# A change to a kernel

A Trainium2 kernel in raw Bass. Each change is traced through the code before it is run; then its result is given, and at the end why.

## The inputs

From the reference program:

~~~python
D_MODEL = 1024
BATCH = 1
SEQ = 512
DEPTH = 2
CHUNK = 64
Q_BLOCK = 128
N_MEM = 256
EPS = 1e-6
DA_HEADS = 4
DA_DIM = 64
DA_VDIM = 2 * DA_DIM
SB_HEADS = 4
SB_DIM = 64
MLA_HEADS = 4
MLA_NOPE = 64
MLA_ROPE = 32
MLA_V = 64
MLA_Q_RANK = 256
MLA_KV_RANK = 128
ROPE_THETA = 10000.0
NUM_BUCKETS = 32
MAX_DISTANCE = 128
MEM_HEADS = 4
MEM_DIM = 64
D_FF = 4 * D_MODEL
MIX_WIDTH = DA_HEADS * DA_VDIM + SB_HEADS * SB_DIM + MLA_HEADS * MLA_V
IN_SIZES = (DA_HEADS * 2 * DA_DIM, DA_HEADS * 2 * DA_DIM, DA_HEADS * DA_VDIM,
            SB_HEADS * SB_DIM, SB_HEADS * SB_DIM, SB_HEADS * SB_DIM,
            MLA_Q_RANK, MLA_KV_RANK, MLA_ROPE)
IN_COLS = sum(IN_SIZES)
HEAD_DIM = 64
N_MIXERS = 2
A_Q_HEADS = 16
A_KV_HEADS = 4
A_HALF_WINDOW = 128
B_GROUPS = ((128, 1), (512, 4), (2048, 16))
B_Q_HEADS = 8
B_KV_HEADS = 2
D_FF_2 = -(-8 * D_MODEL // (3 * 256)) * 256
A_QKV = (A_Q_HEADS + 2 * A_KV_HEADS) * HEAD_DIM
A_OUT = A_Q_HEADS * HEAD_DIM
N_B_LAYERS = DEPTH // 2
def setup_inputs(seed=0):
    out = dict(first_inputs(seed))
    for name, value in second_inputs(seed + 1).items():
        if name != "x":
            out[name + "_2"] = value
    return out
def setup_inputs(seed=0):
    import zlib
    import numpy as np
    out = dict(_drawn_inputs(seed))
    spreads = {}
    factors = {'mix_norm_g': 3.663,
     'da_q_norm_g': 8.0,
     'da_k_norm_g': 8.0,
     'da_subln_g': 8.0,
     'sb_out_g': 7.999,
     'mla_cq_norm_g': 8.0,
     'mla_ckv_norm_g': 6.316,
     'mla_q_norm_g': 8.0,
     'mla_k_norm_g': 8.0,
     'mla_out_g': 8.0,
     'memx_norm_g': 8.0,
     'mem_norm_g': 8.0,
     'mem_q_norm_g': 8.0,
     'mem_k_norm_g': 8.0,
     'ffn_norm_g': 3.57,
     'norm_mix_2': 6.577,
     'norm_ffn_2': 3.848,
     'a_sink_2': 8.0}
    for name, (base, spread) in spreads.items():
        noise = np.random.default_rng([zlib.crc32(name.encode()), seed]).standard_normal(out[name].shape)
        drawn = base * np.exp(spread * noise) if base else spread * noise
        out[name] = jnp.asarray(drawn.astype(out[name].dtype))
    for name, factor in factors.items():
        out[name] = (out[name] * factor).astype(out[name].dtype)
    return out
~~~

## The kernel

This version passes the check below. Parts that the changes do not touch are left out, as marked.

~~~python
import math
from contextlib import ExitStack
import numpy as np
import concourse.bass as bass
from concourse import mybir
F32 = mybir.dt.float32
F32R = mybir.dt.float32r
ACT = mybir.ActivationFunctionType
ALU = mybir.AluOpType
AX = mybir.AxisListType
P = 128
D = 1024
S = 512
KT = D // P
QT = S // P
# ... lines 16 to 21 left out
HD = 64
# ... lines 23 to 28 left out
FF_CHUNKS = D_FF // 256
# ... lines 30 to 40 left out
PN_LAYER = PN_FF + 2 * FF_CHUNKS
# ... lines 42 to 44 left out
G_IN, G_UQ, G_OUT, G_MQ, G_MO, G_FF = 3, 25, 32, 40, 42, 50
G_LAYER = G_FF + 2 * FF_CHUNKS
G_A = LAYERS * G_LAYER
G_B = G_A + 28 + 4 * FF2_CHUNKS
F_MIX = 25
F_LAYER = F_MIX + 8 * FF_CHUNKS
# ... lines 51 to 53 left out
ST_LAYER = 2
# ... lines 55 to 62 left out
BANKS = 4
SLOTS = 3
C_ID, C_ONE, C_NTRI, C_NONE, C_SBM, C_SBN, C_RECT = [P * i for i in range(7)]
C_EPS = C_RECT + P
# ... lines 67 to 173 left out
        self.left_act = sem("left_act")
        self.left_dve = sem("left_dve")
        self.g_tile = sem("g_tile")
        self.g_evac = sem("g_evac")
        self.f_tile = sem("f_tile")
# ... lines 179 to 207 left out
        self.bias = sem("wa_bias")
# ... lines 209 to 223 left out
        self.kv_ss = sem("mx_kv_ss")
        self.kv_rt = sem("mx_kv_rt")
        self.kv_r = sem("mx_kv_r")
# ... lines 227 to 285 left out
        self.dg = sem("me_dg")
# ... lines 287 to 293 left out
        self.hi = sem("raw_hi")
        self.lo = sem("raw_lo")
# ... lines 296 to 315 left out
        self.dg = sem(kind + "_dg")
# ... lines 317 to 324 left out
def build(nc, t, out):
    with ExitStack() as ctx:
# ... lines 327 to 332 left out
        HF = nc.alloc_sbuf_tensor_at("HF", [P, 2 * KT, S], F32, offset=h_at)
# ... lines 334 to 337 left out
        PROJ = sb("PROJ", [P, 18, S])
        PROJR = nc.alloc_sbuf_tensor_at("PROJR", [P, 18, S], F32R, offset=proj_at)
# ... lines 340 to 350 left out
        ATTR = nc.alloc_sbuf_tensor_at("ATTR", [P, 2560], F32R, offset=att_at)
        PTS = sb("PTS", [P, 2, S])
        SQ = sb("SQ", [P, 2, S])
        rs_at = nc.sbuf_base
        RS = sb("RS", [P, 2, S])
# ... lines 356 to 361 left out
        C = sb("C", [P, C_ALL])
# ... lines 363 to 366 left out
        SM = sb("SM", [P, 54])
# ... lines 368 to 373 left out
        PS = ctx.enter_context(nc.psum_tensor("PS", [P, 8, S], F32))
# ... lines 375 to 379 left out
        da = Attention(sem, "da", 0, split=False)
        mix = Mix(sem)
# ... lines 382 to 385 left out
        ident, ones = C[:, C_ID:C_ID + P], C[:, C_ONE:C_ONE + P]
# ... lines 387 to 389 left out
        eps = C[:, C_EPS:C_EPS + 1]
# ... lines 391 to 393 left out
        q_nope, q_rope, k_rope = PROJ[:, 4:6, :], PROJ[:, 6, :], PROJ[:, 7, :]
# ... lines 395 to 397 left out
        cq_lo = ATTR[:, 1536:2560].rearrange("p (t n) -> p t n", t=2)
        sq_kv = RS[:, 1, :]
        sq_cq = SQ
        sq_ya = PROJ[:, 4, :], PROJ[:, 5, :], PROJ[:, 6, :], HF[:, 7, :]
        sq_ml = [PTS[:, 0, :], PTS[:, 1, :]] + [HF[:, 13, :], HF[:, 14, :], HF[:, 15, :], HF[:, 5, :]]
        kv_root = SM[:, 0:QT]
# ... lines 404 to 423 left out
        TN_YA, TN_ML, TN_YB, TN_YC = range(4)
        TN_SQ = (0, 4, 9, 11, 12, 13)
        fed_bank = lambda n: 5 if n in (21, 22) else 6 + n % 2
# ... lines 427 to 530 left out
        def enter(eng, k):
            eng.wait_ge(s.left_pe, k)
            eng.wait_ge(s.left_act, k)
            eng.wait_ge(s.left_dve, k)
            apart(eng)
        @block.sync
        def _(sp):
# ... lines 538 to 610 left out
            def swiglu(l, first):
                def up(b, at, f0):
                    panel(b, at, KT, 256, t["ffn_w_in_2"][l, :, bass.ds(f0, 256)])
                b0 = first % 2
                for j in range(2):
                    up((b0 + j) % 2, first + j, j * D_FF2)
                with sp.Fori(0, (FF2_CHUNKS - 1) // 2) as c2:
                    for e in range(2):
                        at = c2 * 6 + (first + 2 + 3 * e)
                        for j in range(2):
                            up((b0 + e + j) % 2, at + j, c2 * 512 + ((e + 1) * 256 + j * D_FF2))
# ... lines 622 to 630 left out
            for x, pair in enumerate(DIL_PANELS):
                b, at = (PN_B + x) % 2, PN_B + x
                if pair is None:
# ... lines 634 to 654 left out
        def _(pool):
# ... lines 656 to 683 left out
                pool.tensor_scalar(y, y, gain, 1.0, ALU.mult, ALU.mult).then_inc(s.m_hi, 1)
                pool.wait_ge(s.m_hi, KT + 2 * i + 2)
                pool.tensor_tensor(mem_half(1, 1, i), y, mem_half(1, 0, i).bitcast(F32), ALU.subtract).then_inc(s.m_lo, 1)
            for L in range(LAYERS):
                pb = L * PN_LAYER
                for n in range(PN_IN + 8):
                    split(pb + n)
                for n in range(PN_IN + 8, PN_OUT):
# ... lines 692 to 698 stand in the diff
                for x, y in enumerate((q_rope, k_rope)):
                    pool.wait_ge(s.f_tile, L * F_LAYER + 5 + x + 1)
                    pool.tensor_tensor(y, y, cos, ALU.mult).then_inc(mix.cos, 1)
                for n in range(PN_OUT + 1, PN_LAYER):
                    split(pb + n)
                    i = (n - PN_FF) // 2 - 1
                    if L == 0 and (n - PN_FF) % 2 and 0 <= i < KT:
# ... lines 706 to 709 left out
            for h in range(A_Q):
                pool.tensor_scalar(win_bias(h), near, nsl_a[:, h, :], None, ALU.mult).then_inc(wa.bias, 1)
# ... lines 712 to 725 left out
        def _(pe):
# ... lines 727 to 729 left out
            def panel_t(b, at, tiles, g, bank0=0, n=S, tile_sem=None, evac=None, act=None, between=None):
                tile_sem, evac = tile_sem or s.g_tile, evac or s.g_evac
                act = act or (lambda k, lo: (Hl if lo else Hh)[:, k, 0:n])
                begin(at)
                first = True
                for j, (ks, m) in enumerate(tiles):
                    bank = PS[0:m, bank0 + j % BANKS, 0:n]
                    pe.wait_ge(evac, g + (j + 1))
                    for i, (col, k) in enumerate(ks):
                        end = i == len(ks) - 1
# ... lines 740 to 781 left out
            def fill_s(bank, toks, n, ks, w, act_k, tokens, begun):
                for q, i in enumerate(toks):
                    o = PS[:, bank, q * n:q * n + n]
                    for c, k in enumerate(ks):
                        hi, lo = tokens(Hh, act_k(k), i), tokens(Hl, act_k(k), i)
                        whi, wlo = w(WH, k), w(WL, k)
                        oo = o if len(whi.shape) == 2 else o.rearrange("p (h c) -> p h c", h=whi.shape[1])
                        ins = mm(oo, lo, whi, start=c == 0, stop=False)
                        if begun and q == 0 and c == 0:
# ... lines 791 to 853 left out
            def transpose_p(a, at, u, kts):
                pe.wait_ge(a.dg, at)
# ... lines 856 to 913 left out
            for L in range(LAYERS):
                pb, gb, st, nb, nn = L * PN_LAYER, L * G_LAYER, L * ST_LAYER, L * 8, L * 2
# ... lines 916 to 919 left out
                pe.wait_ge(s.g_evac, gb + 3)
                for i in range(MT):
                    for k in range(KT):
                        hi, lo = (mem_half(L, x, k)[:, P * i:P * i + P] for x in range(2))
# ... lines 924 to 940 left out
                pe.wait_ge(s.g_evac, BANKS + gb + G_IN)
                panel_t(1, pb + (PN_IN + 1), two_tiles(), g + 2, 2)
                pe.wait_ge(me.k_r, L + 1)
                for j in range(2):
                    for c in range(MT):
                        for hh in range(2):
                            a = 32 * c + 2 * j + hh
                            ins = mm(PS[HD * hh:HD * hh + HD, 7, 256 * j + P * c:256 * j + P * c + P],
                                     ident[0:HD, a:a + 1].to_broadcast([HD, HD]), memk_root, start=True, stop=True)
# ... lines 950 to 952 left out
                head_sums(da, L * 8, 0, 1)
# ... lines 954 to 960 left out
                head_sums(da, L * 8, 1, 1)
                values(0, 1)
                pe.wait_ge(s.hri, L + 1)
                head_spread(da, 0, range(4, 8))
                begin(pb + (PN_IN + 5))
                values(1, 0)
                pe.wait_ge(da.qk, L * 8 + 4)
                head_spread(da, 1, range(4, 8))
                values(1, 1)
                def dense_steps():
# ... lines 971 to 990 left out
                    for i in range(QT):
# ... lines 992 to 994 left out
                        for k in range(KT):
                            hi, lo, c = plain_tokens(Hh, k, i), plain_tokens(Hl, k, i), slice(k * 256, k * 256 + 256)
                            ins = mm(bank, lo, WH[0][:, c], start=k == 0, stop=False)
                            if i == 0 and k == 0:
                                ins.then_inc(s.panels_begun, 1)
                            mm(bank, hi, WL[0][:, c], start=False, stop=False)
                            ins = mm(bank, hi, WH[0][:, c], start=False, stop=k == KT - 1)
# ... lines 1002 to 1004 left out
                def scores(u):
                    h, i = divmod(u, QT)
                    n = causal(i)
                    if u == 0:
                        pe.wait_ge(da.qk, L * 8 + 8)
                    if u < 2:
                        pe.wait_ge(s.g_evac, BANKS + g + 11 + u)
                    if u >= 2:
                        pe.wait_ge(da.dg, L * 16 + u - 1)
                    for m in range(2):
                        r = slice(HD * m, HD * m + HD)
                        mm(PS[:, 2 * m + u % 2, 0:n], PROJ[r, h, P * i:P * i + P], PROJ[r, DA_HEADS + h, 0:n],
                           start=True, stop=True).then_inc(da.s, 1)
                def pt(u):
                    i = u % QT
                    pe.wait_ge(da.dg, L * 16 + u + 1)
                    if u:
                        pe.wait_ge(da.pc, L * 16 + u)
                    for c in range(i + 1):
                        p0 = S * (u % SLOTS) + c * P
                        ins = pe.transpose(PS[:, 4, c * P:c * P + P], ATT[:, p0:p0 + P], ident)
                    ins.then_inc(da.pt, 1)
                def pv(u):
                    h, i = divmod(u, QT)
                    pe.wait_ge(da.pc, L * 16 + (u + 1))
                    if i == 0 and h:
                        pe.wait_ge(da.y, L * DA_HEADS + h)
                    for c in range(i + 1):
                        ins = mm(PS[:, 5, P * i:P * i + P], dav[:, c, h * P:h * P + P], PTS[:, u % 2, c * P:c * P + P],
                                 start=c == 0, stop=c == i)
                    if i == QT - 1:
                        ins.then_inc(da.o, 1)
                b = (pb + PN_UQ) % 2
                fb, tn, gu = L * F_LAYER, L * 5, gb + G_UQ
                def token_sums(n, bank, parts, more=False):
                    for x, (sel, sq) in enumerate(parts):
                        pe.wait_ge(mix.sq, L * 13 + TN_SQ[n] + min(x + 1, TN_SQ[n + 1] - TN_SQ[n]))
# ... lines 1042 to 1060 stand in the diff
                    if u == 0:
                        pe.wait_ge(da.qk, L * 8 + 7)
                        next(dense)
                    if u < n_units:
                        scores(u)
                    for x in steps[1 if u == 0 else 0:len(steps) // 2]:
                        next(dense)
                    if u >= 2:
                        pt(u - 2)
                    if u == n_units:
                        begin(pb + PN_UQ)
                    if u >= n_units:
                        up_query(u - n_units)
                    for x in steps[len(steps) // 2:]:
# ... lines 1075 to 1083 stand in the diff
                    pe.wait_ge(s.f_evac, fb + n + (4 if n == 22 else 3))
                    return PS[:, fed_bank(n), :]
                def token_spread(bank, n, row, wide=HD):
                    for c in range(QT):
                        for x in range(P // wide):
                            a = 32 * c + row + x
# ... lines 1090 to 1106 stand in the diff
                token_spread(feed(3), TN_YA, 4, P)
                for j in range(2):
                    pe.wait_ge(s.g_evac, gu + BANKS)
                    fill_s((5 + j) % BANKS, (2 * j, 2 * j + 1), 256, [0],
                           lambda W, k: W[b][:, 1024:1280],
                           lambda k: 4, plain_tokens, False)
                token_spread(feed(4), TN_YA, 6, P)
                def sb_scores(tp):
                    it = L * 2 + tp
                    order = (0, 2), (1, 0), (0, 0), (1, 1), (0, 1), (1, 2), (0, 3), (1, 3)
                    for x, (hh, j) in enumerate(order):
                        r = slice(HD * hh, HD * hh + HD)
                        if x == 5:
# ... lines 1120 to 1157 left out
                def out_steps():
                    for i in range(KT):
# ... lines 1160 to 1163 left out
                        bank = feed(OUT_FEED[i])
                        for k in range(4):
# ... lines 1166 to 1172 left out
                            if k == 3:
                                ins.then_inc(s.f_tile, 1)
# ... lines 1175 to 1179 left out
                pe.wait_ge(s.g_evac, gu + 7 + BANKS)
                pe.wait_ge(mix.rt, tn + TN_YA + 1)
# ... lines 1182 to 1184 left out
                token_sums(TN_ML, 5, [(sums_lhs(0, False), sq_ml[0]), (sums_lhs(1, False), sq_ml[1]), (quart(0), sq_ml[2]),
                                      (quart(1), sq_ml[3]), (sums_lhs(2, False), sq_ml[4]), (sums_lhs(3, False), sq_ml[5]),
                                      (C[:, C_CQ:C_CQ + 32], sq_cq[:, 0, :]), (C[:, C_CQ:C_CQ + 32], sq_cq[:, 1, :])]).then_inc(mix.ss, 1)
                for x, y in enumerate((q_rope, k_rope)):
                    mm(feed(5 + x), ROT[:, :], y, start=True, stop=True).then_inc(s.f_tile, 1)
# ... lines 1190 to 1196 left out
                pe.wait_ge(mix.r, tn + TN_ML + 1)
                for x in range(4):
                    token_spread(feed(11 + x), TN_ML, 2 * x)
                for x in range(2):
                    token_spread(feed(15 + x), TN_ML, 4 * x, MLA_ROPE)
# ... lines 1202 to 1257 left out
                for u in range(2 * QT):
                    if u + 2 < 2 * QT:
                        scores(u + 2)
                    if u in (2, 3):
                        pe.wait_ge(mix.r, tn + TN_YB + 1)
# ... lines 1263 to 1270 left out
                begun = []
# ... lines 1272 to 1289 left out
                pe.wait_ge(mix.r, tn + TN_YC + 1)
# ... lines 1291 to 1293 left out
                pe.wait_ge(mix.rt, tn + TN_YC + 1)
                for k in (4, 5):
                    output(4, k)
                pe.wait_ge(mix.r, tn + TN_YC + 2)
# ... lines 1298 to 1399 left out
                def up(c):
                    hidden_t(1, pb + 2 * c + PN_FF - 1, 2 * (c % 2), s.ulo, L * 32 + c * 2 - 2,
                             (lambda: norm_spread(nn + 1)) if c == 1 else None)
# ... lines 1403 to 1457 left out
            def swiglu(first, g0, f0, u0, norm, between=None):
                b0 = first % 2
                def up(c, e, b, at):
                    hidden_t(b, at, 0, s.r32, c * 2 + (u0 - 66))
                    hidden_t((b + 1) % 2, at + 1, 2, s.ulo, c * 2 + u0)
# ... lines 1463 to 1606 left out
            def dense_steps():
                b = (PN_B + 4) % 2
                begin(PN_B + 4)
                for x in range(4):
# ... lines 1611 to 1613 left out
                    for k in range(KT):
                        hi, lo, c = plain_tokens(Hh, k, x), plain_tokens(Hl, k, x), slice(k * 256, k * 256 + 256)
# ... lines 1616 to 1792 left out
            for i in range(QT - 1):
                pe.transpose(PS[:, 4 + i, 3 * P:S], PROJ[:, KT - 1, P * i:P * i + P], ident).then_inc(s.f_tile, 1)
# ... lines 1795 to 1797 left out
            ins.then_inc(s.f_tile, 1)
        @block.scalar
        def _(act):
# ... lines 1801 to 1808 left out
            def norm_root(b, sums=7):
                act.wait_ge(s.nsum, b + KT)
                f(RS[:, 0, 0:P], PS[:, sums, 0:P], ACT.Sqrt, scale=1.0 / D, bias=eps).then_inc(s.nrs, 1)
# ... lines 1812 to 1818 left out
            def norm_roots(b, tiles, src, width):
# ... lines 1820 to 1822 left out
                f(RS[:, 0, 0:P], PS[:, 7, 0:P], ACT.Sqrt, scale=1.0 / width, bias=eps).then_inc(s.nrs, 1)
            def norm_high(b, tiles, dst=0, shift=None, order=lambda x: x):
                for i in range(tiles):
# ... lines 1826 to 1828 left out
                    else:
                        f(Hh[:, dst + i, :], order(h32[:, i % 3, :]), ACT.Identity, bias=shift(i)).then_inc(s.nhi, 1)
# ... lines 1831 to 1844 left out
            def head_roots(a, stage, tiles, width=HD):
                act.wait_ge(a.ss, (stage + 1) * tiles // 4)
                at = 3 * (stage + a.turn)
                f(PS[:, 7, :], PS[:, 7, :], ACT.Sqrt, scale=1.0 / width, bias=eps).then_inc(s.hr, 1)
# ... lines 1849 to 1854 left out
            def exp_unit(a, at, u, n):
                act.wait_ge(a.nm, at)
                b, p0 = u % SLOTS, S * (u % SLOTS)
                f(ATT[:, p0:p0 + n], PS[:, b, 0:n], ACT.Exp, bias=nmx(b), accum_out=lsum(b)).then_inc(a.e, 1)
# ... lines 1859 to 1888 left out
            f(SM[:, SM_MR:SM_MR + MT], SM[:, SM_MS:SM_MS + MT], ACT.Sqrt, scale=1.0 / D, bias=eps).then_inc(s.su_act, 1)
            act.wait_ge(s.su_pc, 1)
            f(SM[:, SM_C:SM_C + KT], PA[:, 104:112], ACT.Silu)
            for i in range(KT):
                act.wait_ge(s.su_tr, i + 1)
                f(mem_half(0, 0, i), PS[:, i % BANKS, 0:N_MEM], ACT.Copy, scale=pa1[:, G_MEM, 0, i, :]).then_inc(s.m_hi, 1)
            root_next()
            for i in range(1, KT, 2):
# ... lines 1897 to 1901 left out
                if i == 1:
                    act.dma_start(scratch.rearrange("m (c r) j -> (m c) r j", c=16),
                                  ATT[:, 0:REL].rearrange("p (r j) -> p r j", r=1).to_broadcast([P, 8, REL])).then_inc(s.skew_out, 16)
# ... lines 1905 to 1908 left out
            f(NSINK[:, :, :], SINK[:, :, :], ACT.Copy, scale=-1.0).then_inc(s.nsink, 1)
# ... lines 1910 to 1915 left out
            act.drain().then_inc(s.left_act, 1)
            for L in range(LAYERS):
                gb, st, nb, nn = L * G_LAYER, L * ST_LAYER, L * 8, L * 2
                enter(act, st + 1)
# ... lines 1920 to 1922 left out
                for j in range(2):
                    copy_fill(MEMK[:, j, :], j, gb + j, n=N_MEM)
                    act.wait_ge(s.g_evac, BANKS + gb + j + 1)
# ... lines 1926 to 1932 left out
                f(memk_root, PS[0:HD, 3, 0:P], ACT.Sqrt, scale=1.0 / HD, bias=eps[0:HD, :]).then_inc(me.k_rt, 1)
                copy_fill(MEMV[:, :, :], 2, gb + 2)
                g = gb + G_IN
                for x in range(8):
                    copy_fill(PROJ[:, x, :], x % BANKS, g + x)
                    act.wait_ge(s.g_evac, BANKS + g + x + 1)
                    head_square(da, L * 8, x, PROJ[:, x, :])
                head_roots(da, L, 8)
# ... lines 1941 to 1945 left out
                def take_dense(x):
                    bank = 6 + x % 2
                    if x < 2:
                        act.wait_ge(s.g_tile, g + 12 + x + 1)
                        f(sq_cq[:, x, :], PS[:, bank, :], ACT.Square)
                        f(PROJR[:, 12 + x, :], PS[:, bank, :], ACT.Copy, scale=PC[:, K_CQ0 + x, L, :]).then_inc(mix.cq_hi, 1)
                    elif x == 2:
                        act.wait_ge(s.g_evac, BANKS + g + 14)
                        act.wait_ge(s.g_tile, g + 15)
                        f(sq_kv, PS[:, bank, :], ACT.Square)
                        f(PROJ[:, 14, :], PS[:, bank, :], ACT.Copy).then_inc(s.g_evac, 1)
                    elif x in (4, 5):
                        act.wait_ge(s.g_tile, g + 12 + x + 1)
                        f(PROJ[:, 4 + x, :], PS[:, bank, :], ACT.Copy, scale=HD ** -0.5).then_inc(s.g_evac, 1)
# ... lines 1960 to 1964 left out
                for u in range(n_units + 2):
                    if u == n_units + 1:
                        root_next()
                    if u < n_units:
                        n = causal(u % QT)
                        y, z = ATT[:, S * (u % SLOTS):S * (u % SLOTS) + n], PS[:, 2 + u % 2, 0:n]
                        for m in range(2):
                            act.wait_ge(da.m, L * 32 + (2 * u + m + 1))
                            f(z if m else y, z if m else y, ACT.Exp, scale=-1.0, bias=nmx(u % 2, 2)[:, m:m + 1],
                              accum_out=lsum(u % 2, 2)[:, m:m + 1]).then_inc(da.e, 1)
                    if u >= 2:
                        n = causal((u - 2) % QT)
                        act.wait_ge(da.pt, L * 16 + (u - 1))
                        f(PTS[:, u % 2, 0:n], PS[:, 4, 0:n], ACT.Copy).then_inc(da.pc, 1)
                    for x in da_dense(u) if u < n_units else ():
                        take_dense(x)
                    if u >= 5 and u % QT == 1:
                        h = u // QT - 1
# ... lines 1983 to 1991 stand in the diff
                def high(k):
                    act.wait_ge(mix.yn, L * KT + k + 1)
                    f(Hh[:, k, :], PS[:, fed_bank(Y_FEED[k]), :], ACT.Copy).then_inc(mix.yh, 1)
                def taken(n, dst, square_to=None, scale=1.0):
                    bank = PS[:, n % BANKS, :]
                    act.wait_ge(s.g_tile, gu + n + 1)
                    if square_to is not None:
# ... lines 1999 to 2014 stand in the diff
                high(2)
                high(3)
                psf = PS[:, :, :].rearrange("p a n -> p (a n)")
                def stick(tp):
                    it = L * 2 + tp
                    act.wait_ge(mix.z, it + 1)
                    if tp:
# ... lines 2022 to 2026 left out
                    for hh in range(2):
                        act.wait_ge(mix.x, it * 6 + hh + 1)
                        f(sb_head(ATT, hh), sb_head(ATT, hh), ACT.Exp, scale=-1.0).then_inc(mix.x, 1)
                    for hh in range(2):
                        act.wait_ge(mix.x, it * 6 + 2 + hh + 1)
                        f(sb_head(ATT, hh), sb_head(ATT, hh), ACT.Ln, bias=1.0).then_inc(mix.x, 1)
# ... lines 2033 to 2047 left out
                token_root(TN_YB, 5, 1.0 / HD, eps)
                for u in range(-1, 2 * QT):
                    if u + 1 < 2 * QT:
# ... lines 2051 to 2053 left out
                        for hh in range(2):
                            act.wait_ge(mix.m, L * 16 + 2 * (u + 1) + hh + 1)
                            f(ml_p(u + 1, hh)[:, 0:n], ml_s(u + 1, hh)[:, 0:n], ACT.Exp, bias=ml_nmx(u + 1, hh),
# ... lines 2057 to 2061 left out
                    if u in (2, 3):
                        high(2 + u)
# ... lines 2064 to 2072 left out
                high(6)
                token_root(TN_YC + 1, 5, 1.0 / HD, C[:, C_YCB:C_YCB + 1])
                high(7)
                def raw_high(n, g, dst, gain):
                    for i in range(KT):
                        act.wait_ge(s.g_evac, BANKS + g + i + 1)
                        f(dst[:, i, :], X[:, i, :], ACT.Copy, scale=pa1[:, gain, L, i, :]).then_inc(raw.hi, 1)
# ... lines 2080 to 2082 left out
                raw_high(L * 16, gb + G_OUT, PROJR, G_MEMX)
                act.wait_ge(s.g_tile, gb + G_MQ + 1)
                f(mem_q[:, 0, :], PS[:, 0, :], ACT.Copy, scale=PC[:, K_MEMQ, L, :]).then_inc(me.q0, 1)
# ... lines 2086 to 2089 left out
                f(mem_root, PS[:, 2, 0:P], ACT.Sqrt, scale=1.0 / HD, bias=C[:, C_MLB:C_MLB + 1]).then_inc(me.rt, 1)
                f(SM[:, SM_MR:SM_MR + 1], eps, ACT.Exp)
# ... lines 2092 to 2094 left out
                for u in range(2 * QT + 1):
                    if u < 2 * QT:
                        tp, i = divmod(u, QT)
                        for hh in range(2):
                            act.wait_ge(me.nm, L * 8 + u + 1)
                            f(mem_p(u, hh), PS[:, 4 + 2 * (u % 2) + hh, 0:N_MEM], ACT.Exp, scale=mem_rs[:, i, 2 * tp + hh:2 * tp + hh + 1],
                              bias=mem_nm(u)[:, hh:hh + 1], accum_out=mem_l(u)[:, hh:hh + 1]).then_inc(me.e, 1)
# ... lines 2102 to 2110 left out
                f(RS[:, 0, 0:P], PS[:, 7, 0:P], ACT.Sqrt, scale=1.0 / D, bias=eps).then_inc(s.nrs, 1)
                act.wait_ge(s.nbc, nn + 2)
                f(RS[:, 1, :], PS[:, 7, :], ACT.Copy).then_inc(raw.rs, 1)
                for c in range(FF_CHUNKS):
                    for j in range(2):
                        act.wait_ge(s.g_evac, gb + c * 2 + (G_FF + j + 5))
# ... lines 2117 to 2120 left out
                act.drain().then_inc(s.left_act, 1)
# ... lines 2122 to 2136 left out
            for j in range(2):
                d = PROJ[:, 8 + 2 * j, :], PROJ[:, 9 + 2 * j, :]
                lo, hi = slice(0, HD), slice(HD, P)
# ... lines 2140 to 2143 left out
                f(d[1][hi, :], PS[hi, j, :], ACT.Copy).then_inc(s.g_evac, 1)
            for j in range(2):
                copy_fill(av[:, 2 * j:2 * j + 2, :], 2 + j, G_A + 2 + j)
            def query(T, bank):
                act.wait_ge(s.g_tile, G_A + 4 + T + 1)
                f(PROJ[:, T, :], PS[:, bank, :], ACT.Copy, scale=HD ** -0.5).then_inc(s.g_evac, 1)
            for T in range(2):
                query(T, T)
            for p in range(WIN_PAIRS + 4):
# ... lines 2153 to 2156 left out
                if p < WIN_PAIRS:
                    act.wait_ge(wa.sink, p + 1)
                    k0, k1 = window(p % QT)
                    for hh in range(2):
                        act.wait_ge(wa.m, 2 * p + hh + 1)
                        y = win_p(p, hh)[:, 0:1 + P * (k1 - k0)]
                        f(y, y, ACT.Exp, scale=-1.0, bias=dil_nmx(p, hh), accum_out=dil_lsum(p, hh)).then_inc(wa.e, 1)
# ... lines 2164 to 2174 left out
            act.drain().then_inc(s.left_act, 1)
# ... lines 2176 to 2180 left out
            act.drain().then_inc(s.left_act, 1)
            enter(act, ST_B)
            norm_high(32, KT, shift=lambda i: MOD[:, 48 + i:49 + i], order=by_residue)
            for j in range(B_GROUPS):
                d = PROJ[:, 12 + 2 * j, :], PROJ[:, 13 + 2 * j, :]
                lo, hi = slice(0, HD), slice(HD, P)
# ... lines 2187 to 2190 left out
                f(d[1][hi, :], PS[hi, j, :], ACT.Copy).then_inc(s.g_evac, 1)
            copy_fill(bv0, 3, G_B + 3)
            def query(T, bank):
                act.wait_ge(s.g_tile, G_B + T + 1)
                o = DIL_TILES[T] % (B_Q // 2)
                f(PROJ[:, DIL_TILES[T], :], PS[:, bank, :], ACT.Copy, scale=C[:, C_SLB + o:C_SLB + o + 1]).then_inc(s.g_evac, 1)
            for T in range(4, 8):
                query(T, T % BANKS)
            for p in range(DIL_PAIRS + 4):
# ... lines 2200 to 2207 left out
                if p < DIL_PAIRS:
                    for hh in range(2):
                        act.wait_ge(di.m, 2 * p + hh + 1)
                        y = dil_p(p, hh)
                        f(y, y, ACT.Exp, scale=-1.0, bias=dil_nmx(p, hh), accum_out=dil_lsum(p, hh)).then_inc(di.e, 1)
# ... lines 2213 to 2222 left out
            act.drain().then_inc(s.left_act, 1)
# ... lines 2224 to 2227 left out
            for i in range(KT):
# ... lines 2229 to 2232 left out
                f(PROJ[:, i, :], X[:, i, :], ACT.Copy, scale=pafin[:, i:i + 1]).then_inc(s.nh, 1)
            act.wait_ge(s.nsum, 48 + KT + 1)
            f(end_rs, PS[:, 7, 0:QT], ACT.Sqrt, scale=1.0 / D, bias=eps).then_inc(s.nrs, 1)
            act.wait_ge(s.nbc, 9)
            act.wait_ge(s.nrinv, 9)
            for i in range(QT):
                f(projf[:, 4096 + D * i:4096 + D * i + S], PS[:, i, :], ACT.Copy, scale=end_rs[:, i:i + 1]).then_inc(s.nhi, 1)
        @block.vector
        def _(dve):
            v = dve
            def norm_inverse(n):
                v.wait_ge(s.nrs, n + 1)
                v.reciprocal(RS[:, 0, 0:P], RS[:, 0, 0:P]).then_inc(s.nrinv, 1)
            def norm(b, n, tiles, src, gain, dst=0, shift=None, order=lambda x: x):
                v.wait_ge(s.nbc, n + 1)
                for i in range(tiles + 1):
# ... lines 2249 to 2252 left out
                    if i >= 1:
                        o = i - 1
                        v.wait_ge(s.nhi, b + i)
                        hi = Hh[:, dst + o, :].bitcast(F32)
                        if shift is None:
                            v.tensor_tensor(Hl[:, dst + o, :], h32[:, o % 3, :], hi, ALU.subtract).then_inc(s.nlo, 1)
                        else:
                            v.scalar_tensor_tensor(Hl[:, dst + o, :], order(h32[:, o % 3, :]), shift(o), hi, ALU.add, ALU.subtract).then_inc(s.nlo, 1)
# ... lines 2261 to 2266 left out
            def softmax_units(a, base, n, width):
                for u in range(n + 1):
# ... lines 2269 to 2272 left out
                    if u >= 1:
                        v.wait_ge(a.e, at)
                        v.reciprocal(rsum(o), lsum(o)).then_inc(a.r, 1)
# ... lines 2276 to 2278 left out
                    if u >= 1:
                        y = slot(u - 1, width(u - 1))
                        v.wait_ge(a.r, at)
                        v.tensor_scalar(y, y, rsum(o), None, ALU.mult).then_inc(a.dg, 1)
            def split_out(a, at, dst, src, hi):
                v.wait_ge(a.y, at)
                v.tensor_tensor(dst, src, hi, ALU.subtract).then_inc(a.yl, 1)
# ... lines 2286 to 2288 left out
            def roots_inverse(a, stage):
                at = 3 * (stage + a.turn)
                v.wait_ge(s.hr, at + 1)
                v.reciprocal(PS[:, 7, :], PS[:, 7, :]).then_inc(s.hr, 1)
# ... lines 2293 to 2303 left out
            v.tensor_copy(RS[0:32, 0, 0:P].rearrange("p (m c) -> p m c", m=8),
                          projf[0:32, 6144 + REL:6144 + REL + 8].rearrange("p (m o) -> p m o", o=1).to_broadcast([32, 8, 16])).then_inc(s.su_rb, 1)
            for x, y in enumerate((ident, sbneg, rect)):
                v.tensor_copy(EXACT[:, x, :], y)
            v.wait_ge(s.su_act, 2 + MT + 1)
            v.reciprocal(SM[:, SM_MS:SM_MS + MT], SM[:, SM_MR:SM_MR + MT]).then_inc(s.su_ri, 1)
# ... lines 2310 to 2345 left out
            v.drain().then_inc(s.left_dve, 1)
            for L in range(LAYERS):
                gb, st, nb, nn = L * G_LAYER, L * ST_LAYER, L * 8, L * 2
                enter(v, st + 1)
# ... lines 2350 to 2352 left out
                v.reciprocal(memk_root, memk_root).then_inc(me.k_r, 1)
# ... lines 2354 to 2366 left out
                pair_norms(da, L, 8, lambda x: PROJ[:, x, :], lambda x: PC[:, K_DAK if x >= 4 else K_DAQ, L, :], lambda x: 4 + x % 4)
                n_units = DA_HEADS * QT
                for u in range(n_units + 1):
                    if u < n_units:
                        h, n = u // QT, causal(u % QT)
                        y, z = ATT[:, S * (u % SLOTS):S * (u % SLOTS) + n], PS[:, 2 + u % 2, 0:n]
                        for m in range(2):
                            v.wait_ge(da.s, L * 32 + 2 * u + m + 1)
                            v.tensor_tensor_reduce(z if m else y, z if m else PS[:, u % 2, 0:n], DB[:, h * 2 + m, S - n:S], -1.0, 3e38,
                                                   ALU.add, ALU.min, nmx(u % 2, 2)[:, m:m + 1]).then_inc(da.m, 1)
                    if u >= 1:
# ... lines 2378 to 2380 left out
                        v.wait_ge(da.e, L * 32 + 2 * u)
                        v.reciprocal(rsum(o, 2), lsum(o, 2)).then_inc(da.r, 1)
                        v.wait_ge(da.r, at + 1)
                        v.tensor_scalar(r1, r1, NLAM[:, L, :], None, ALU.mult).then_inc(da.r, 1)
                        v.tensor_scalar(y, y, r0, None, ALU.mult).then_inc(da.r, 1)
                        v.wait_ge(da.r, at + 3)
                        v.scalar_tensor_tensor(y, z, r1, y, ALU.mult, ALU.add).then_inc(da.dg, 1)
                    for x in da_dense(u) if u < n_units else ():
                        if x < 2:
# ... lines 2390 to 2402 stand in the diff
                    v.scalar_tensor_tensor(fed(Y_FEED[k]), PROJ[:, Y_TILE[k], :], PC[:, kind, L, :], fed(Y_FEED[k]),
                                           ALU.mult, ALU.mult).then_inc(mix.yn, 1)
                def low(k):
                    v.wait_ge(mix.yh, L * KT + k + 1)
# ... lines 2407 to 2422 stand in the diff
                    v.wait_ge(s.g_tile, gu + 5 + j + 1)
                    v.tensor_copy(mlv[:, 2 * j:2 * j + 2, :], PS[:, (5 + j) % BANKS, :].rearrange("p (i c) -> p i c", i=2)).then_inc(s.g_evac, 1)
                low(2)
                normed(3)
                low(3)
                for x in range(2):
                    n = 5 + x
                    v.wait_ge(s.f_tile, fb + n + 1)
                    v.tensor_tensor(PROJ[:, x, :], fed(n), sin, ALU.mult).then_inc(s.f_evac, 1)
                token_inverse(TN_ML)
                for x, y in enumerate((q_rope, k_rope)):
                    v.wait_ge(s.f_evac, BANKS + fb + 5 + x + 1)
# ... lines 2435 to 2455 left out
                for x in range(4):
                    n = 11 + x
                    y = k_nope[:, x - 2, :] if x >= 2 else q_nope[:, x, :]
                    v.wait_ge(s.f_tile, fb + n + 1)
                    v.scalar_tensor_tensor(y, y, PC[:, K_MLAK if x >= 2 else K_MLAQ, L, :], fed(n), ALU.mult, ALU.mult).then_inc(s.f_evac, 1)
                for x, y in enumerate((q_rope, k_rope)):
                    n = 15 + x
                    v.wait_ge(s.f_tile, fb + n + 1)
# ... lines 2464 to 2479 left out
                token_inverse(TN_YB)
                out(7)
                for u in range(2 * QT):
# ... lines 2483 to 2489 left out
                    if u in (2, 3):
                        low(2 + u)
# ... lines 2492 to 2494 left out
                token_inverse(TN_YC)
                normed(6)
                low(6)
                token_inverse(TN_YC + 1)
                normed(7)
                low(7)
                def raw_low(i, n, dst, hi, gain):
                    v.wait_ge(raw.hi, n + i + 1)
                    v.scalar_tensor_tensor(dst, X[:, i, :], pa1[:, gain, L, i, :], hi.bitcast(F32), ALU.mult, ALU.subtract).then_inc(raw.lo, 1)
                for i in range(KT + 1):
                    if i < KT:
                        residual(i, i, s.g_tile, s.g_evac, gb + G_OUT + i)
                    if i >= 1:
                        raw_low(i - 1, L * 16, PROJR[:, KT + i - 1, :], PROJR[:, i - 1, :], G_MEMX)
                v.wait_ge(s.g_tile, gb + G_MQ + 2)
                v.tensor_scalar(mem_q[:, 1, :], PS[:, 1, :], PC[:, K_MEMQ, L, :], None, ALU.mult).then_inc(me.q1, 1)
                v.wait_ge(me.tr, L + 1)
                v.reciprocal(mem_rs, PS[:, 3, 0:P].rearrange("p (i x) -> p i x", i=QT)[:, :, 0:MEM_HEADS]).then_inc(me.r, 1)
# ... lines 2513 to 2525 left out
                for u in range(2 * QT):
                    v.wait_ge(me.e, L * 16 + 2 * u + 2)
                    v.reciprocal(mem_rl(u), mem_l(u)).then_inc(me.l, 1)
                    v.wait_ge(me.l, L * 8 + u + 1)
                    for hh in range(2):
                        y = mem_p(u, hh)
                        v.tensor_scalar(y, y, mem_rl(u)[:, hh:hh + 1], None, ALU.mult).then_inc(me.dg, 1)
# ... lines 2533 to 2542 left out
                v.reciprocal(RS[:, 0, 0:P], RS[:, 0, 0:P]).then_inc(s.nrinv, 1)
                v.wait_ge(raw.rs, L + 1)
                def lo(c, e):
                    for j in range(2):
                        v.wait_ge(s.g_tile, gb + c * 2 + (G_FF + j + 1))
# ... lines 2548 to 2590 left out
                v.drain().then_inc(s.left_dve, 1)
# ... lines 2592 to 2730 left out
~~~

## The check

Each version is built for the chip and then run in the instruction-level simulator with its race detector on. The run must end, and the outputs must be finite and agree with the reference within bounds. A version can fail by a data race, a semaphore race, a deadlock, NaN or inf, wrong values, a read of memory that it has not written, or a refusal by the build. The simulator fills memory that was never written with NaN and refuses most reads of bytes that still belong to an earlier tile.

## Change 1, to the kernel above

~~~diff
--- before.py
+++ after.py
@@ -692,7 +692,7 @@
                     for q in range(4):
                         split_part(pb + n, q, 16 * L + 4 * (n - PN_IN - 8) + q)
                 split(pb + PN_OUT)
-                pool.wait_ge(mix.kv_ss, L + 1)
+                enter(pool, L * ST_LAYER + 2)
                 pool.memset(eps_l, 0.0)
                 pool.tensor_tensor(sq_ml[3], PROJ[:, 15, :], PROJ[:, 15, :], ALU.mult).then_inc(mix.rope, 1)
                 pool.tensor_scalar(k_rope, PROJ[:, 15, :], PC[:, K_ROPEK, L, :], 1.0, ALU.mult, ALU.mult).then_inc(mix.rope, 1)
@@ -1042,19 +1042,21 @@
                         for c in range(QT):
                             ins = mm(PS[32 * c:32 * c + 32, bank, 0:P], sel, sq[:, P * c:P * c + P], start=x == 0, stop=x == len(parts) - 1 and not more)
                     return ins
-                def up(n, ks, hi, lo, col):
-                    bank = PS[:, n % BANKS, :]
-                    pe.wait_ge(s.g_evac, gu + n + 1)
-                    for k in range(ks):
+                def up(n, ks, hi, lo, col, begun=0, ended=None):
+                    bank, ended = PS[:, n % BANKS, :], ks if ended is None else ended
+                    if begun == 0:
+                        pe.wait_ge(s.g_evac, gu + n + 1)
+                    for k in range(begun, ended):
                         c = slice(col + 384 * k, col + 384 * k + P)
                         ins = mm(bank, WL[b][:, c], hi(k), start=k == 0, stop=False)
                         if n == 0 and k == 0:
                             ins.then_inc(s.panels_begun, 1)
                         mm(bank, WH[b][:, c], lo(k), start=False, stop=False)
                         ins = mm(bank, WH[b][:, c], hi(k), start=False, stop=k == ks - 1)
-                    ins.then_inc(s.g_tile, 1)
-                def up_query(x):
-                    up(x, 2, lambda k: PROJR[:, 12 + k, :], lambda k: cq_lo[:, k, :], P * x)
+                    if ended == ks:
+                        ins.then_inc(s.g_tile, 1)
+                def up_query(x, begun=0, ended=2):
+                    up(x, 2, lambda k: PROJR[:, 12 + k, :], lambda k: cq_lo[:, k, :], P * x, begun, ended)
                 dense, n_units = dense_steps(), DA_HEADS * QT
                 for u in range(n_units + 2):
                     steps = da_steps(u) if u < n_units else ()
@@ -1075,9 +1077,18 @@
                         next(dense)
                     if u >= 2:
                         pv(u - 2)
-                up_query(2)
+                pe.wait_ge(da.dg, L * 16 + 16)
+                for c in range(QT):
+                    ins = mm(PS[:, 3, c:c + 1], sq_kv[:, P * c:P * c + P], ones[:, 0:1], start=True, stop=True)
+                ins.then_inc(mix.kv_ss, 1)
                 token_sums(TN_YA, 4, [(sums_lhs(x, True), sq_ya[x]) for x in range(4)]).then_inc(mix.ss, 1)
+                pe.wait_ge(s.g_evac, gu + BANKS)
+                pe.wait_ge(mix.kv_r, L + 1)
+                for c in range(QT):
+                    ins = mm(PS[:, fed_bank(0), P * c:P * c + P], kv_root[:, c:c + 1].to_broadcast([P, P]), ident, start=True, stop=True)
+                ins.then_inc(s.f_tile, 1)
                 pe.drain().then_inc(s.left_pe, 1)
+                up_query(2, 0, 1)
                 enter(pe, st + 2)
                 emptied = lambda n: fb + BANKS + n + 1
                 def feed(n):
@@ -1090,17 +1101,10 @@
                             ins = mm(bank[wide * x:wide * x + wide, P * c:P * c + P], ident[:, a:a + 1].to_broadcast([P, wide]), roots(n),
                                      start=True, stop=True)
                     ins.then_inc(s.f_tile, 1)
-                for c in range(QT):
-                    ins = mm(PS[:, 5, c:c + 1], sq_kv[:, P * c:P * c + P], ones[:, 0:1], start=True, stop=True)
-                ins.then_inc(mix.kv_ss, 1)
-                pe.wait_ge(mix.kv_r, L + 1)
-                bank = feed(0)
-                for c in range(QT):
-                    ins = mm(bank[:, P * c:P * c + P], kv_root[:, c:c + 1].to_broadcast([P, P]), ident, start=True, stop=True)
-                ins.then_inc(s.f_tile, 1)
                 pe.wait_ge(mix.r, tn + TN_YA + 1)
-                for x in range(2):
-                    token_spread(feed(1 + x), TN_YA, 2 * x, P)
+                token_spread(feed(1), TN_YA, 0, P)
+                up_query(2, 1, 2)
+                token_spread(feed(2), TN_YA, 2, P)
                 pe.wait_ge(s.f_evac, emptied(0))
                 for tp in range(2):
                     up(3 + tp, 1, lambda k: Hh[:, 4, :], lambda k: Hl[:, 4, :], 768 + P * tp)
@@ -1983,9 +1987,7 @@
                         act.wait_ge(da.o, L * DA_HEADS + (h + 1))
                         square(sq_ya[h], PS[:, 5, :])
                         f(PROJ[:, h, :], PS[:, 5, :], ACT.Copy).then_inc(da.y, 1)
-                act.drain().then_inc(s.left_act, 1)
-                enter(act, st + 2)
-                fb, tn, gu = L * F_LAYER, L * 5, gb + G_UQ
+                tn, gu = L * 5, gb + G_UQ
                 def token_root(n, bank, scale, bias):
                     act.wait_ge(mix.ss, tn + n + 1)
                     f(roots(n), PS[:, bank, 0:P], ACT.Sqrt, scale=scale, bias=bias).then_inc(mix.rt, 1)
@@ -1999,16 +2001,18 @@
                         square(square_to, bank)
                     return f(dst, bank if len(dst.shape) == 2 else bank.rearrange("p (i c) -> p i c", i=dst.shape[1]), ACT.Copy, scale=scale)
                 act.wait_ge(mix.kv_ss, L + 1)
-                f(kv_root, PS[:, 5, 0:QT], ACT.Sqrt, scale=1.0 / P, bias=eps).then_inc(mix.kv_rt, 1)
+                f(kv_root, PS[:, 3, 0:QT], ACT.Sqrt, scale=1.0 / P, bias=eps).then_inc(mix.kv_rt, 1)
                 token_root(TN_YA, 4, 1.0 / HD, eps)
                 taken(0, q_nope[:, 0, :], sq_ml[0]).then_inc(s.g_evac, 1)
-                taken(1, q_nope[:, 1, :], sq_ml[1]).then_inc(s.g_evac, 1)
+                act.drain().then_inc(s.left_act, 1)
+                enter(act, st + 2)
                 act.wait_ge(mix.kv_n, L + 1)
                 f(Hh[:, 4, :], PS[:, 6, :], ACT.Copy).then_inc(mix.kv_hi, 1)
+                taken(1, q_nope[:, 1, :], sq_ml[1]).then_inc(s.g_evac, 1)
                 act.wait_ge(s.g_tile, gu + 3)
                 square(sq_ml[2], PS[:, 2, :])
+                high(0)
                 f(q_rope, PS[:, 2, :], ACT.Copy, scale=PC[:, K_ROPEQ, L, :]).then_inc(s.g_evac, 1)
-                high(0)
                 high(1)
                 for tp in range(2):
                     taken(3 + tp, k_nope[:, tp, :], sq_ml[4 + tp]).then_inc(s.g_evac, 1)
@@ -2390,13 +2394,16 @@
                             v.wait_ge(mix.cq_hi, L * 2 + x + 1)
                             v.scalar_tensor_tensor(cq_lo[:, x, :], PS[:, 6 + x % 2, :], PC[:, K_CQ0 + x, L, :], PROJR[:, 12 + x, :].bitcast(F32),
                                                    ALU.mult, ALU.subtract).then_inc(s.g_evac, 1)
-                v.drain().then_inc(s.left_dve, 1)
-                enter(v, st + 2)
                 fb, tn, gu = L * F_LAYER, L * 5, gb + G_UQ
                 fed = lambda n: PS[:, fed_bank(n), :]
                 def token_inverse(n):
                     v.wait_ge(mix.rt, tn + n + 1)
                     v.reciprocal(roots(n), roots(n)).then_inc(mix.r, 1)
+                v.wait_ge(mix.kv_rt, L + 1)
+                v.reciprocal(kv_root, kv_root).then_inc(mix.kv_r, 1)
+                token_inverse(TN_YA)
+                v.drain().then_inc(s.left_dve, 1)
+                enter(v, st + 2)
                 def normed(k):
                     kind = K_SUBLN if k < 4 else K_SBO if k < 6 else K_MLAO
                     v.wait_ge(s.f_tile, fb + Y_FEED[k] + 1)
@@ -2407,16 +2414,13 @@
                     v.tensor_tensor(Hl[:, k, :], fed(Y_FEED[k]), Hh[:, k, :].bitcast(F32), ALU.subtract).then_inc(s.f_evac, 1)
                 def out(i):
                     residual(i, 6 + OUT_FEED[i] % 2, s.f_tile, s.f_evac, fb + OUT_FEED[i])
-                v.wait_ge(mix.kv_rt, L + 1)
-                v.reciprocal(kv_root, kv_root).then_inc(mix.kv_r, 1)
-                token_inverse(TN_YA)
                 v.wait_ge(s.f_tile, fb + 1)
                 v.scalar_tensor_tensor(fed(0), PROJ[:, 14, :], PC[:, K_CKV, L, :], fed(0), ALU.mult, ALU.mult).then_inc(mix.kv_n, 1)
                 v.wait_ge(mix.kv_hi, L + 1)
                 v.tensor_tensor(Hl[:, 4, :], fed(0), Hh[:, 4, :].bitcast(F32), ALU.subtract).then_inc(s.f_evac, 1)
                 normed(0)
+                low(0)
                 normed(1)
-                low(0)
                 low(1)
                 normed(2)
                 for j in range(2):
~~~

### Trace

1. The diff, in order.
 - Pool: `pool.wait_ge(mix.kv_ss, L + 1)` becomes `enter(pool, L * ST_LAYER + 2)`, ahead of `eps_l`, `sq_ml[3]` (HF 14) and `k_rope` (PROJ 7).
 - PE `up`: gains `begun`/`ended`, so one accumulation may be issued in two parts. It waits only when `begun == 0` and increments `g_tile` only at the end.
 - PE before the stage line: the `sq_kv` sums go to PS bank 3 (was 5), and the `kv_root` spread to bank 6 moves ahead of `left_pe`. The first half of `up_query(2)` goes between the drain and `enter`.
 - PE after it: the second half of `up_query(2)` goes between `feed(1)` and `feed(2)`.
 - ACT: the root of `kv`, the root of TN_YA and `taken(0)` precede `left_act`; `taken(1)` follows `kv_hi`; `high(0)` precedes the `q_rope` copy of bank 2.
 - DVE: both reciprocals precede `left_dve`; `low(0)` precedes `normed(1)`.

2. Pool. For L=0 the wait is for 2 on the three `left_*` semaphores, which setup raises to 1 and this stage line to 2. No printed step before those increments needs Pool's `sq_ml[3]` or `k_rope`. PROJ 7 is last read by `scores` and HF 14 by dense matmuls, both before PE's drain. This closes.

3. Counter convention. `act.wait_ge(s.g_evac, BANKS + gb + j + 1)` follows the evacuation of tile gb+j, so `g_evac` carries BANKS=4 credits. Tile gu+n needs `g_evac >= gu+n+1`, meaning tile n-4 is emptied. `f_evac` has the same credit: `emptied(n)` is fb+4+n+1.

4. Bank 3 and SM. Unit 15 puts its m=1 scores in bank 2+1=3, and DVE reads them as `z` until `da.dg`. The new `pe.wait_ge(da.dg, L * 16 + 16)` precedes the write. Does `kv_root` = SM 0:4 clash with softmax columns? ACT writes it only after `kv_ss`, which follows that same `da.dg` count; every unit's softmax is finished. `sq_kv` comes from `take_dense(2)`, earlier on the ACT queue than the `da.pc` 16 that `pv(15)` awaits. `up(3)` rewrites bank 3 only after `emptied(0)`, whose chain passes through `kv_rt`. This closes.

5. Bank 6. Dense tiles used banks 6 and 7. The new `pe.wait_ge(s.g_evac, gu + BANKS)` asks for gu tiles emptied. Could `taken(0)` supply one of those counts in place of a late dense evacuation? It follows `mix.ss`, which PE raises after `da.dg` 16. DVE's dense evacuations in iterations up to 15 precede the `da.dg` of iteration 16, and ACT's own precede `taken(0)` on its queue. No substitution is possible.

6. Early `taken(0)`. It writes PTS 0 and PROJ 4. PROJ 4 is also `sq_ya[0]`, read by `token_sums(TN_YA, ...)`. `token_root` first waits `mix.ss`, raised by the last of those matmuls, and `pv(14)`, the last reader of PTS 0, is earlier on PE. The Trainium skill's TensorE page says matmuls complete in program order. This closes.

7. Deadlock at the line. PE waits `kv_r`: PE raises `kv_ss`, ACT `kv_rt`, DVE `kv_r`, all before any `enter`. DVE's `token_inverse(TN_YA)` needs `mix.rt` from ACT, which needs `mix.ss`, raised before PE's wait. ACT's `taken(0)` needs g_tile gu+1, already raised. All three engines reach their `left_*` increments. Afterwards `feed(2)` waits f_evac fb+5, supplied through `kv_n` and `kv_hi`; ACT does `kv_hi` before `taken(1)`. No cycle.

8. Split accumulation in bank 2. k=0 opens with `start=True`; k=1 resumes with `start=False` and stops. In between PE writes bank 7 (`feed(1)`). The skill's PSUM page limits a start's clearing to its own bank and quadrants, so bank 2's bits stay. The single g_tile increment arrives at the end.

9. Evacuation of bank 2. ACT now runs: `square(sq_ml[2], PS[:, 2, :])`, `high(0)`, then `f(q_rope, PS[:, 2, :], ...).then_inc(s.g_evac, 1)`. The next writer of bank 2 is `fill_s((5 + j) % BANKS, ...)` with j=1: 6 % 4 = 2. What makes that writer wait for the `q_rope` copy?
 - Its wait is `pe.wait_ge(s.g_evac, gu + BANKS)`, i.e. zero tiles of gu emptied, already true before the stage line.
 - `up(4)` asked for gu+5, met by `taken(0)` alone. Tile 6 emptied by count would need gu+7.
 - `feed(3)` waits f_evac fb+3+3 = fb+6, two fed tiles emptied: tile 0 and `low(0)`.
 - `feed(4)` stands after both fills.

10. Testing the indirect edge. Before the change, `low(0)` waited `mix.yh` from `high(0)`, and `high(0)` followed the `q_rope` copy on ACT. So f_evac fb+2 emptied tiles implied that bank 2 had been read. After the change `high(0)` comes first: `low(0)` can finish, PE passes `feed(3)` and both waits, while the copy of bank 2 may still be reading. DVE's move of `low(0)` ahead of `normed(1)` releases PE sooner still. `normed(1)` waits only a PE tile and gives no ACT edge. The later `high(1)` on ACT does follow the copy, but it feeds `low(1)`, which `feed(3)` does not count.

11. Could the fill's own operands supply an edge? It reads `Hh[:, 4, :]`, `Hl[:, 4, :]` and panel weights; the first two are ready at `emptied(0)`. The printed part of `fill_s` has no wait before its first matmul. For j=0, bank 1: `taken(1)` still precedes `high(0)`, so that one stays ordered. Bank 2 has no edge in L=0, and L=1 repeats it.

12. Overlap in fact. ACT reads all 512 columns of bank 2 in the copy directly after `high(0)`. PE arrives after `low(0)`, a spread and the j=0 fill, so by duration the copy may often end first; that is timing, not order. The PSUM page says ScalarE reads and TensorE writes in one bank and quadrant must be semaphore-guarded, and nothing here guards them.

13. Remaining places. `low(0)` before `normed(1)` matches the f_tile order. `fb` dropped from ACT has no printed use there. `roots(n)` lies in lines left out, so its address is not judged.

14. Weighing. The stage-line moves close through `da.dg`, `mix.ss` and the queue orders. The single fault is in bank 2: the ACT `q_rope` read against PE's j=1 `fill_s` write, whose only ordering ran through `high(0)` and was cut by the swap. It is unordered on every schedule, though values might survive. The forecast is a data race reported on PSUM bank 2.

Verdict before the run: it fails with a data race (chance of passing: 17 in 100).

### Result

The version failed with a data race.

~~~text
PsumBankConflict: PSUM bank conflict (core 0): PE WRITE(PS) and the earlier Activation READ(PS) both use PSUM bank 2, partitions 0-31, and nothing orders them: the earlier instruction is Activation instruction #173 and engine PE is only synchronized with Activation instructions through #172.
Prior Instruction I-15053 : ACT Activation out=[dt.float32@PROJ_set+3072:[[9216, 128], [1, 512]]] in=[dt.float32@PS_set+1024:[[4096, 128], [1, 512]], 0, dt.float32@PC_set+24:[[28, 128], [1, 1]], 0] func=ActivationFunctionType.Copy  update:S[g_evac]++1
Current Instruction I-3327 :  PE Matmult wait:S[g_evac]>=29 out=[dt.float32@PS_set+1024:[[4096, 128], [1, 256]]] in=[dt.float32r@WH1_set+1024:[[2048, 128], [1, 256]], dt.float32r@Hl_set+2304:[[4096, 128], [1, 128]]] start_tensor_calc=True stop_tensor_calc=False tile_size=(128, 128) tile_position=(0, 0) 
~~~

## Trying a fix

Steps 9 to 11 found this: Activation #173 is the `q_rope` copy of bank 2, and the PE write waiting for `g_evac>=29` (gu 25 plus BANKS) is the j=1 `fill_s`. Tile gu+5+j needs `gu + BANKS + 2 + j`; stating it keeps `high(0)` early.

~~~diff
--- before.py
+++ after.py
@@ -1111,5 +1111,5 @@
                 token_spread(feed(3), TN_YA, 4, P)
                 for j in range(2):
-                    pe.wait_ge(s.g_evac, gu + BANKS)
+                    pe.wait_ge(s.g_evac, gu + BANKS + 2 + j)
                     fill_s((5 + j) % BANKS, (2 * j, 2 * j + 1), 256, [0],
                            lambda W, k: W[b][:, 1024:1280],
~~~

For j=1 the wait counts `taken(0)`, `taken(1)` and the `q_rope` copy. The DVE evacuation of tile 5 cannot stand in, since it follows `low(1)` and thus `high(1)`, after the copy. The copy needs only `feed(1)` and `normed(0)`, so no cycle forms. Later ACT increments follow on its queue. The remaining risk is a second fault in omitted lines or in the moved stage line. Chance of passing: 85 in 100.

The patched version passed the check.

The run confirms the edge in the simulator; the patched version was not run on a chip. The j=1 fill now waits for bank 2's copy, which cures the fault and gives up only that overlap. At j=0 the count repeats an order that `low(0)` already gave. "The copy needs only `feed(1)` and `normed(0)`" is false: it also stands behind `kv_n` and g_tile gu+3, both supplied before this wait, so no cycle forms.

## Why change 1 failed

The rule is that a PSUM bank's next writer must be ordered after the read that empties it. The check requires an ordered pair, and the Trainium skill's PSUM page asks that such accesses be guarded with semaphores by bank and quadrant, not by address. Before the change `high(0)` stood behind the `q_rope` copy, so `low(0)` and `feed(3)` carried that order. On the chip the data could be wrong if the two overlap; whether they do is timing.

The trace in hindsight. The forecast was right. Steps 9 and 10 decided it, and what they conclude holds: the fill's wait counts no emptied tile of the group, and `feed(3)` counts only fed tile 0 and `low(0)`. The words "Tile 6 emptied" in step 9 are wrong: by step 3, gu+7 is the count at which tile 6 may be written, and it means that tile 2 is emptied. The message bears out step 11 on `fill_s`: its first bank 2 matmul carries only the loop's wait. Step 10 takes `Y_FEED[0]` to be the first spread, and that table is left out. The moves that steps 2 to 8 close stand in the patched version, which passed.

To carry over. When a copy that empties a PSUM bank is moved behind another instruction on its engine, find which later semaphore carried its completion to the bank's next writer, and check that the writer's own wait, or another chain of waits ahead of it, still orders it after that evacuation.
